# Gated linear-recurrence layer, then attention layer, on prompt and sample tokens

A Trainium2 kernel in Tile, and a series of changes to it. Each change is traced through the code, then its result is given.

`layer_a` projects 544 token columns (512 prompt, 32 sample) through weights split into a high and a low `F32R` part, and `dense` sums three products per block in PSUM over the halves in `HALF`. `pre_a` and `pre_b` prepare decay and key tiles for each of eight head pairs, and `step` carries the recurrent state through chunks of 64 tokens, alternating matmuls on `cps` and `yps` banks with vector, scalar and GpSimd work. `gn` normalises the result per head, sending its row statistics through DRAM, and the last loop of `layer_a` adds the residual, and the lines after it leave `self.hbc`, the norm factor, for `layer_b`. `layer_b` walks `PLANB`, interleaving rotated projections, score and value products and gating. The string plans fix the order of the code; the framework adds the semaphores, and `bufs`, given for a pool or for a tile, bounds how many tiles of a tag are live.

## The inputs

The reference program's inputs, by name, type and shape:

~~~text
x_prompt: float32 [1, 512, 1024]
x_sample: float32 [8, 4, 1024]
state_wkv: float32 [1, 8, 16, 64, 64]
state_shift: float32 [1, 8, 1024]
cache_kv_g0: float32 [8, 128, 2, 16, 64]
cache_kv_g1: float32 [8, 512, 2, 16, 64]
cache_kv_g2: float32 [8, 512, 2, 16, 64]
a_ln: float32 [1, 1024]
a_mu: float32 [1, 6, 1024]
a_w_in: float32 [1, 4, 1024, 1024]
a_w0: float32 [1, 1024]
a_w_lora_a: float32 [1, 1024, 64]
a_w_lora_b: float32 [1, 64, 1024]
a_a0: float32 [1, 1024]
a_a_lora_a: float32 [1, 1024, 64]
a_a_lora_b: float32 [1, 64, 1024]
a_v0: float32 [0, 1024]
a_v_lora_a: float32 [0, 1024, 32]
a_v_lora_b: float32 [0, 32, 1024]
a_k_k: float32 [1, 1024]
a_k_a: float32 [1, 1024]
a_r_k: float32 [1, 16, 64]
a_gn_w: float32 [1, 1024]
a_gn_b: float32 [1, 1024]
a_w_out: float32 [1, 1024, 1024]
kv_ln: float32 [1024]
w_kv: float32 [1024, 6144]
b_ln: float32 [1, 1024]
b_w_in: float32 [1, 1024, 4096]
b_w_out: float32 [1, 1024, 1024]
final_ln: float32 [1024]
~~~

## The kernel

This version passes the check below. Parts that the changes do not touch are left out, as marked.

~~~python
import numpy as np
import concourse.bass as bass
import concourse.tile as tile
from concourse import mybir
from contextlib import ExitStack
F32 = mybir.dt.float32
F32R = mybir.dt.float32r
AF = mybir.ActivationFunctionType
ALU = mybir.AluOpType
AX = mybir.AxisListType
PSUM = bass.MemoryType.PSUM
DRAM = bass.MemoryType.DRAM
P = 128
D = 1024
KT = 8
NP_ = 512
NS = 32
NT = NP_ + NS
HALF = ((0, 256), (256, 288))
H = 16
L = 64
NH = 10
NV = 3
NZ = 2
NM = 2
NB = 10
NX = 8
NRH = 5
NPT = 2
NPTB = 2
ENG = dict(xk="gvgvgvgv", xr="vvvvvvvv", xv="gggggggg", xz="gggggggg", kp="v", al="v", rh="v", bk="g", w="sv", mv="sv",
           uv="gg", bt="s", kt="s", pr="s", ak="s", yc="v", ye="s", bo="gg", w1="ssss", tt="s")
NPU = 2
NPD = 2
NPY = 1
BOTH = (0, 7, 8, 15, 16, 23, 24)
NQ = 4
NPC = 1
PLANB = """K00 Q00 K01 Q01 K02 Q02 k00 s00 s01 x00 V00 V01 V02 v00 t00 t01 t02 t03 z00 m00 K10 Q10 K11 Q11 K12
# ... lines 40 to 47 left out
NBH = 8
NQK = 12
NVK = 6
NCV = 3
NDB = 2
NSB = 2
NPB = 1
NMB = 2
ENGB = dict(pt="vs", vtok="s", nat="s")
NCH = 8
NR = 2
PLAN = """r0 a0 r1 b0 a1 r2 b1 T0 a2 r3 b2 a3 r4 b3 T1 r5 r6 r7 X2 X0 v0 v1 o0 o1 v2 o2
# ... lines 60 to 64 left out
GN_EPS = 64e-5
RMS_EPS = 1e-6
DEC = 0.6065306597126334
NEG = -1e30
(P_ALN, P_MU, P_W0, P_A0, P_KK, P_KA, P_RK, P_GW, P_GB, P_KVLN, P_BLN, P_FLN) = (
    0, 1, 7, 8, 9, 10, 11, 12, 13, 14, 15, 16)
NPRM = 17
MU_R, MU_K, MU_V, MU_Z, MU_W, MU_A = 1, 2, 3, 4, 5, 6
class Kern:
    def __init__(self, tc, I, O, dbg=None, stop=None):
        self.tc, self.nc, self.I, self.O = tc, tc.nc, I, O
        self.dbg_fn = dbg
        self.stop = stop
    def dbg(self, name, ap):
        if self.dbg_fn is not None:
            self.dbg_fn(self.nc, name, ap)
    def bpair(self, name):
        t = self.bp.tile([P, 2 * NT], F32R, name=name, tag="B")
        return t[:, 0:NT], t[:, NT:2 * NT]
    def H_(self, name, dt=F32, wide=False):
        t = self.hp.tile([P, 560], dt, name=name, tag="H")
        return t if wide else t[:, 0:NT]
    def eng(self, op, i=0):
        e = ENG[op] if op in ENG else ENGB[op]
        e = e[i % len(e)]
        return {"v": self.nc.vector, "g": self.nc.gpsimd, "s": self.nc.scalar}[e]
    def mv_(self, op, out, in_, i=0):
        e = self.eng(op, i)
        (e.copy if e is self.nc.scalar else e.tensor_copy)(out, in_)
    def common(self, ctx):
        tc, nc = self.tc, self.nc
        self.cp = ctx.enter_context(tc.tile_pool(name="const", bufs=1))
        self.ident = self.cp.tile([P, P], F32, name="ident")
        nc.sync.dma_start(out=self.ident, in_=self.I["cst"][:, 0:P])
        self.prm = self.cp.tile([P, NPRM, KT], F32, name="prm")
        nc.scalar.dma_start(out=self.prm, in_=self.I["prm"])
        self.ones = self.cp.tile([P, P], F32, name="ones")
        nc.vector.memset(self.ones, 1.0)
        self.epsr = self.cp.tile([P, 3], F32, name="epsr")
        self.warm = self.epsr[:, 2:3]
        nc.vector.memset(self.epsr[:, 0:1], RMS_EPS)
        nc.vector.memset(self.epsr[:, 1:2], GN_EPS)
        nc.scalar.activation(self.warm, self.epsr[:, 0:1], AF.Sqrt)
        self.dp = ctx.enter_context(tc.tile_pool(name="dscr", bufs=1, space=DRAM))
        self.wst = ctx.enter_context(tc.tile_pool(name="wst", bufs=2))
        self.bp = ctx.enter_context(tc.tile_pool(name="ba", bufs=NB))
        self.whl = ctx.enter_context(tc.tile_pool(name="whl", bufs=2))
    def load_w(self, src, gain=None):
        nc = self.nc
        st = self.wst.tile([P, KT, P], F32, name="wst", tag="wst")
        nc.sync.dma_start(out=st, in_=src)
        hi = self.whl.tile([P, KT, P], F32R, name="whi", tag="whi")
        lo = self.whl.tile([P, KT, P], F32R, name="wlo", tag="wlo")
# ... lines 118 to 127 left out
    def dense(self, w, xs, evac, both=False):
        nc = self.nc
        hi, lo = w
        def mm(ps, hf, kt):
            c0, n = HALF[hf]
            xh, xl = xs[kt]
            for i, (a, x) in enumerate(((hi, xh), (hi, xl), (lo, xh))):
                nc.tensor.matmul(ps[:, :n], lhsT=a[:, kt, :], rhs=x[:, c0:c0 + n], start=(kt == 0 and i == 0),
                                 stop=(kt == KT - 1 and i == 2))
        for hfs in (((0, 1),) if both else ((0,), (1,))):
            ps = {hf: self.pd.tile([P, 512], F32, name="dps", tag="d") for hf in hfs}
# ... lines 139 to 144 left out
    def split(self, src, name, eng=None):
        nc = self.nc
        hi, lo = self.xpair(name)
        nc.scalar.copy(hi, src)
        (eng or nc.vector).tensor_tensor(lo, src, hi.bitcast(F32), op=ALU.subtract)
        return hi, lo
    def sq_add(self, tot, x, kt, tmp, halves=False):
        for c0, n in HALF if halves else ((0, NT),):
            c = slice(c0, c0 + n)
            if kt == 0:
                self.nc.scalar.activation(tot[:, c], x[:, c], AF.Square)
            else:
                self.nc.scalar.activation(tmp[:, c], x[:, c], AF.Square)
                self.nc.vector.tensor_tensor(tot[:, c], tot[:, c], tmp[:, c], op=ALU.add)
    def rms(self, sq, psum, sp):
        nc = self.nc
        ps = psum("rsum")
        r = sp.tile([P, 6], F32, name="rtok", tag="sst", bufs=4)
        nc.vector.memset(r, 1.0)
        for b in range(5):
            n = min(P, NT - P * b)
            nc.tensor.matmul(ps[0:n, b:b + 1], lhsT=sq[:, P * b:P * b + n], rhs=self.ones[:, 0:1], start=True, stop=True)
        for c, n in ((slice(0, 4), P), (slice(4, 5), NS)):
            nc.scalar.activation(r[0:n, c], ps[0:n, c], AF.Sqrt, bias=self.epsr[0:n, 0:1], scale=1.0 / D)
        nc.vector.reciprocal(r, r)
        out = psum("rbc")
        for b in (4, 0, 1, 2, 3):
            n = min(P, NT - P * b)
            o = out[:, P * b:P * b + n] if b < 4 else ps[:, 32:64]
            nc.tensor.matmul(o, lhsT=r[0:n, b:b + 1].to_broadcast([n, P]), rhs=self.ident[0:n, 0:n], start=True,
                             stop=True)
        return out, ps[:, 32:64]
    def layer_a(self):
        tc, nc, I, O, prm = self.tc, self.nc, self.I, self.O, self.prm
        with ExitStack() as ctx:
            cp = ctx.enter_context(tc.tile_pool(name="ca", bufs=1))
            self.hp = ctx.enter_context(tc.tile_pool(name="ha", bufs=NH))
            rp = ctx.enter_context(tc.tile_pool(name="ra", bufs=NRH))
            bp = self.bp
            xp = ctx.enter_context(tc.tile_pool(name="xa", bufs=NX))
            mp = ctx.enter_context(tc.tile_pool(name="ma", bufs=NM))
            zp = ctx.enter_context(tc.tile_pool(name="za", bufs=NZ))
            np_ = ctx.enter_context(tc.tile_pool(name="na", bufs=8))
            vp = ctx.enter_context(tc.tile_pool(name="va", bufs=NV))
            sp = ctx.enter_context(tc.tile_pool(name="sa", bufs=2))
            tp = ctx.enter_context(tc.tile_pool(name="ta", bufs=1))
            self.pd = ctx.enter_context(tc.tile_pool(name="pd", bufs=NPD, space=PSUM))
            pt = ctx.enter_context(tc.tile_pool(name="pt", bufs=NPT, space=PSUM))
            pu = ctx.enter_context(tc.tile_pool(name="pu", bufs=NPU, space=PSUM))
            pc = ctx.enter_context(tc.tile_pool(name="pc", bufs=NPC, space=PSUM))
            py = ctx.enter_context(tc.tile_pool(name="py", bufs=NPY, space=PSUM))
            H_ = self.H_
            sl, sv, su, sy = self.sl, self.sv, self.su, self.sy
            scr = {n: self.dp.tile([8, P, NT], F32, name="scr_" + n) for n in "krbcm"}
            rows = [self.dp.tile([4, NP_] if i else [16, NT], F32, name=f"rows{i}") for i in range(5)]
            at = [self.dp.tile([32, 64, 64], F32, name=f"at{g}") for g in range(4)]
            tt = [self.dp.tile([32, 64, 64], F32, name=f"tt{g}") for g in range(4)]
            sa = self.dp.tile([8, 8, 16, 64], F32, name="sas")
            def B_(name):
                return bp.tile([P, 2 * NT], F32, name=name, tag="B")
            def xpair(name):
                t = xp.tile([P, 2 * NT], F32R, name=name, tag="X")
                return t[:, 0:NT], t[:, NT:2 * NT]
            self.xpair = xpair
            def pv(i, kt):
                return prm[:, i, kt:kt + 1]
            def T8(n):
                return pt.tile([P, 512], F32, name=n, tag="t")
            G8 = T8
            def U8(n):
                return pu.tile([P, 512], F32, name=n, tag="u")
            def C8(n):
                return pc.tile([P, 512], F32, name=n, tag="c")
            def R_(name):
                return rp.tile([P, NT], F32, name=name, tag="R")
            def M_(name):
                return mp.tile([P, NT], F32, name=name, tag="M")
            xt = []
            for kt in range(KT):
                t = H_("xt")
                nc.sync.dma_start(out=t, in_=I["xT"][:, kt, :])
                xt.append(t)
            ss = cp.tile([P, KT, 8], F32, name="ss")
            nc.gpsimd.dma_start(out=ss, in_=I["ssT"])
            sel = cp.tile([P, 8, 16], F32, name="sel")
            nc.gpsimd.dma_start(out=sel, in_=I["cst"][:, 512:640])
            msk = cp.tile([P, 2, 64], F32, name="msk")
            nc.gpsimd.dma_start(out=msk, in_=I["cst"][:, 128:256])
            cblk = cp.tile([P, P], F32, name="cblk")
            nc.gpsimd.dma_start(out=cblk, in_=I["cst"][:, 256:384])
            bones = cp.tile([P, P], F32, name="bones")
            nc.gpsimd.dma_start(out=bones, in_=I["cst"][:, 384:512])
            hid = cp.tile([P, NT], F32, name="hid")
            pr2 = cp.tile([P, 5, KT], F32, name="pr2")
# ... lines 239 to 242 left out
            omu = cp.tile([P, 6, KT], F32, name="omu")
            nc.vector.tensor_scalar(omu, prm[:, P_MU:P_MU + 6], -1.0, 1.0, op0=ALU.mult, op1=ALU.add)
            d0 = cp.tile([P, 520], F32, name="d0")
            nc.gpsimd.memset(d0, 1.0)
            nc.gpsimd.memset(d0.rearrange("p (a b) -> p a b", b=65)[:, :, 0:1], 0.0)
            plp = cp.tile([P, 8, 8], F32, name="plp")
            pls = cp.tile([P, 8, 40], F32, name="pls")
# ... lines 250 to 253 left out
            sh = cp.tile([P, KT, 9], F32, name="sh")
            xn = [None] * KT
            def norm(kt):
                t = xn[kt] = np_.tile([P, 560], F32, name="xn", tag="N")
                nc.gpsimd.memset(t[:, 0:1], 0.0)
                nc.gpsimd.tensor_copy(t[:, 513:521], ss[:, kt, :])
                for d, c, n, r in ((1, 0, NP_, bcs[0]), (521, NP_, NS, bcs[1])):
                    nc.vector.scalar_tensor_tensor(t[:, d:d + n], xt[kt][:, c:c + n], pv(P_ALN, kt), r,
                                                   op0=ALU.mult, op1=ALU.mult)
                nc.gpsimd.tensor_copy(sh[:, kt, 0:1], t[:, 512:513])
                nc.gpsimd.tensor_copy(sh[:, kt, 1:9], t[:, 545:553])
# ... lines 265 to 274 left out
            def mixes(s):
                return [self.split(mix(s, kt), "x", self.eng("xr", kt)) for kt in range(KT)]
            W = I["wa"]
            def proj(u, xs, t):
                def evac(hf, c0, n, ps):
                    self.mv_("pr", t[:, c0:c0 + n], ps)
                self.dense(self.load_w(W[u]), xs, evac, both=u in BOTH)
                return t
            def inv_rows(d):
                n = d.shape[0] * d.shape[1] // P
                v = d.rearrange("r n -> (r n)").rearrange("(p m) -> p m", p=P)
                t = sp.tile([P, 68], F32, name="rinv", tag="rinv", bufs=1)[:, 0:n]
                nc.sync.dma_start(out=t, in_=v)
                nc.vector.reciprocal(t, t)
                nc.sync.dma_start(out=v, in_=t)
            def row_bc(j, p):
                r = rows[j]
                t = H_("rowb")[:, 0:r.shape[1]]
                for h in range(2):
                    i = 2 * p + h if j == 0 else 2 * (p % 2) + h
                    nc.sync.dma_start(out=t[64 * h:64 * h + 64], in_=r[i:i + 1, :].to_broadcast([64, r.shape[1]]))
                return t
# ... lines 297 to 303 left out
            def kproj(p):
                t = H_("kT")
                def evac(hf, c0, n, ps):
                    self.mv_("kt", t[:, c0:c0 + n], ps)
                    sq = sp.tile([P, 288], F32, name="sqk", tag="sqk")
                    nc.scalar.activation(sq[:, :n], ps, AF.Square, scale=pv(P_KK, p))
                    nc.tensor.matmul(ssp[hf][0:16, :n], lhsT=sel[:, p, :], rhs=sq[:, :n],
                                     start=(p == 0), stop=(p == 7))
# ... lines 312 to 322 left out
            for kt in range(KT):
                m = [mix(s, kt) for s in (MU_W, MU_A)]
                for hf, (c0, n) in enumerate(HALF):
                    for j in range(2):
                        nc.tensor.matmul(hps[hf][64 * j:64 * j + 64, :n], lhsT=la[j][:, 64 * kt:64 * kt + 64],
                                         rhs=m[j][:, c0:c0 + n], start=(kt == 0), stop=(kt == KT - 1))
            for hf, (c0, n) in enumerate(HALF):
                nc.scalar.activation(hid[0:64, c0:c0 + n], hps[hf][0:64, :n], AF.Tanh)
                nc.scalar.copy(hid[64:128, c0:c0 + n], hps[hf][64:128, :n])
            for p in range(2, 8):
                kproj(p)
            rs = H_("rs")[0:16]
            for hf, (c0, n) in enumerate(HALF):
                o = rs[:, c0:c0 + n]
                nc.vector.tensor_scalar(o, ssp[hf][0:16, :n], 1e-24, None, op0=ALU.max)
                nc.scalar.activation(o, o, AF.Sqrt)
            nc.sync.dma_start(out=rows[0], in_=rs)
            inv_rows(rows[0])
            AL, RH, BK, AK = ([None] * 8 for _ in range(4))
            PRE = [None] * 8
            def pre_a(p):
# ... lines 344 to 347 left out
                lb = sp.tile([P, P], F32, name="lb", tag="lb")
                nc.sync.dma_start(out=lb, in_=I["lb"][:, p * P:(p + 1) * P])
                nrm = row_bc(0, p)
                tw, ta = H_("tw"), H_("ta")
                for j, (dst, b) in enumerate(((tw, 0), (ta, 1))):
                    for hf, (c0, n) in enumerate(HALF):
                        ps = T8("lps")
                        nc.tensor.matmul(ps[:, :n], lhsT=lb[64 * j:64 * j + 64, :],
                                         rhs=hid[64 * j:64 * j + 64, c0:c0 + n], start=True, stop=True)
                        nc.scalar.activation(dst[:, c0:c0 + n], ps[:, :n], AF.Tanh, bias=pr2[:, b, p:p + 1], scale=0.5)
                ll = H_("ll", wide=True)
                lw = ll[:, 0:520]
                lwv = lw.rearrange("p (a b) -> p a b", b=65)
                nc.gpsimd.memset(lwv[:, :, 0:1], 0.0)
                nc.gpsimd.tensor_scalar(lwv[:, :, 1:65], tw[:, 0:NP_].rearrange("p (a b) -> p a b", b=64),
                                        -0.5 * DEC, -0.5 * DEC, op0=ALU.mult, op1=ALU.add)
                nc.gpsimd.memset(ll[:, 520:528], 0.0)
                nc.gpsimd.tensor_scalar(ll[:, 528:560], tw[:, NP_:NT], -0.5 * DEC, -0.5 * DEC,
                                        op0=ALU.mult, op1=ALU.add)
                for j in range(1, 4):
# ... lines 368 to 371 left out
                nc.scalar.activation(pp, ll, AF.Exp)
                nc.scalar.activation(ip, ll, AF.Exp, scale=-1.0)
                ppv = pp[:, 0:520].rearrange("p (a b) -> p a b", b=65)
                ipv = ip[:, 0:520].rearrange("p (a b) -> p a b", b=65)
# ... lines 376 to 379 left out
            def pre_b(p):
# ... lines 381 to 388 left out
                sq = sp.tile([P, 4, NS], F32, name="sq", tag="sq")
# ... lines 390 to 395 left out
                def c64(t):
                    return t[:, 0:NP_].rearrange("p (a b) -> p a b", b=64)
# ... lines 398 to 413 left out
                sqt = sp.tile([P, P], F32, name="sqt", tag="sqt", bufs=1)
                nc.scalar.copy(sqt, ps[:, 0:P])
                nc.sync.dma_start(out=sl.rearrange("q b h c -> (q b) (h c)")[:, p * P:(p + 1) * P], in_=sqt)
                mv = sp.tile([P, 8, 2, 8], F32, name="mv", tag="mv", bufs=1)
# ... lines 418 to 426 left out
                am = sp.tile([64, P], F32, name="am", tag="am")
# ... lines 428 to 431 left out
                amt = sp.tile([64, P], F32, name="amt", tag="am")
# ... lines 433 to 460 left out
            def tinv(g):
                a = tp.tile([P, 1024], F32, name="tA", tag="T", bufs=1)
                x = tp.tile([P, 512], F32, name="tX", tag="tX", bufs=1)
# ... lines 464 to 471 left out
                tm = sp.tile([P, 144], F32, name="tT", tag="tT", bufs=1)
# ... lines 473 to 482 left out
            def tmerge(p):
                g = p // 2
                t = TT[p] = H_("TT")[:, 0:512].rearrange("p (c x) -> p c x", c=8)
                ab = sp.tile([P, 8, 32], F32, name="a21", tag="a21", bufs=1)
# ... lines 487 to 493 left out
                w1 = sp.tile([P, 2, 8, 32], F32, name="w1", tag="w1", bufs=1)
# ... lines 495 to 518 left out
            TT, WW, Y = ([None] * 8 for _ in range(3))
            QQ, MV = {}, {}
            def prechain(p):
# ... lines 522 to 536 left out
                Y[p] = np_.tile([P, 560], F32, name="Y", tag="N")[:, 0:NT]
            RA, RB = slice(0, 64), slice(64, 128)
            def feed(p, i):
# ... lines 540 to 551 left out
                qq = QQ[p, i] = sp.tile([P, 2, 2, 64], F32, name="Q", tag="Q", bufs=NQ)
# ... lines 553 to 555 left out
                mv = MV[p, i] = sp.tile([P, 2, 2, 64], F32, name="mv", tag="MV", bufs=NQ)
                v = pq[0][0:64, 256:512].rearrange("p (e h x) -> p e h x", e=2, h=2)
                self.mv_("mv", mv[RB, :, 0, :], v[:, :, 0, :])
                self.mv_("mv", mv[RA, :, 1, :], v[:, :, 1, :], 1)
                if i == 0:
                    nc.gpsimd.memset(mv[RA, 0, 0, :], 0.0)
                    nc.gpsimd.memset(mv[RB, 0, 1, :], 0.0)
                b2 = bk[:, 2 * i:2 * i + 2]
                nc.gpsimd.tensor_tensor(b2, b2, plp[:, p, 2 * i:2 * i + 2, None].to_broadcast([P, 2, P]), op=ALU.mult)
                for e in range(2):
                    nc.tensor.transpose(pq[1][:, 256 + P * e:384 + P * e], b2[:, e], self.ident)
                self.mv_("bt", b2.rearrange("p c x -> p (c x)"), pq[1][:, 256:512])
            def step(p, c2):
                uv = sp.tile([P, 2, 2, 64], F32, name="uv", tag="uv", bufs=2)
                mv, qq = MV[p, c2], QQ[p, c2]
                self.mv_("uv", uv[RB, :, 0, :], mv[RB, :, 0, :])
                self.mv_("uv", uv[RB, :, 1, :], mv[RA, :, 1, :], 1)
                ps, yp = C8("cps"), py.tile([P, 512], F32, name="yps", tag="y")
                for e in range(2):
                    c, o = 2 * c2 + e, 256 * e
                    for h in range(2):
                        nc.tensor.matmul(ps[RA, o + 64 * h:o + 64 * h + 64], lhsT=WW[p][:, e, c2, h, :],
                                         rhs=mv[:, e, h, :], start=(e == 0 and h == 0), stop=True,
                                         skip_group_check=True)
                    nc.vector.tensor_copy(uv[RA, e].rearrange("p h x -> p (h x)"), ps[RA, o:o + 128])
                    for h, r in ((0, RA), (1, RB)):
                        nc.tensor.matmul(ps[r, o + 128:o + 192], lhsT=BK[p][:, c, 64 * h:64 * h + 64],
                                         rhs=uv[:, e, h, :], start=(e == 0 and h == 1), stop=True,
                                         skip_group_check=True)
                    if c < 7:
                        nx = MV[p, c2 + e]
                        d = (nx[RA, 1 - e, 0, :], nx[RB, 1 - e, 1, :])
                    else:
                        fin = sp.tile([P, 64], F32, name="fin", tag="fin")
                        d = (fin[RA], fin[RB])
                    for h, r in ((0, RA), (1, RB)):
                        nc.vector.scalar_tensor_tensor(d[h], mv[r, e, h, :], plp[r, p, c:c + 1],
                                                       ps[r, o + 128:o + 192], op0=ALU.mult, op1=ALU.add)
                    y = 64 * e
                    for h, r in ((0, RA), (1, RB)):
                        nc.tensor.matmul(yp[r, y:y + 64], lhsT=mv[r, e, h, :], rhs=RH[p][r, c, :],
                                         start=(e == 0), stop=False, skip_group_check=True)
                    for h, r in ((0, RA), (1, RB)):
                        nc.tensor.matmul(yp[r, y:y + 64], lhsT=uv[:, e, h, :], rhs=qq[:, h, e, :],
                                         start=False, stop=True, skip_group_check=True)
                self.mv_("ye", Y[p][:, 128 * c2:128 * c2 + 128], yp[:, 0:128])
                if c2 == 3:
                    nc.sync.dma_start(out=O["wkvp"][p], in_=fin)
            def chain(j):
                p, i = j // 4, j % 4
                if i == 0:
                    feed(p, 0)
                if i < 3:
                    feed(p, i + 1)
                step(p, i)
            def bonus(p):
                t = zp.tile([P, NT], F32, name="bsum", tag="Z")
                nc.sync.dma_start(out=t, in_=scr["b"][p])
                nc.gpsimd.tensor_copy(pls[:, p, 0:32], vT[p][:, NP_:NT])
                self.eng("bo").tensor_tensor(t, t, vT[p], op=ALU.mult)
                self.eng("bo", 1).tensor_scalar(t, t, pv(P_GB, p), None, op0=ALU.add)
                nc.gpsimd.dma_start(out=scr["c"][p], in_=t)
            def sample_lanes():
                for p in range(8):
                    ps = T8("vps")
                    nc.tensor.transpose(ps[0:40, 0:P], pls[:, p, :], self.ident)
                    svt = sp.tile([40, P], F32, name="svt", tag="svt", bufs=1)
# ... lines 623 to 633 left out
                gs = sp.tile([P, 8, 8], F32, name="gs", bufs=1)
# ... lines 635 to 641 left out
                def lane(t, j):
                    return t[:, 64 * j:64 * j + 64]
                def acc(dst, a, sc):
                    nc.vector.scalar_tensor_tensor(dst, a, sc, dst, op0=ALU.mult, op1=ALU.add)
                for t in range(4):
# ... lines 647 to 656 left out
            YS = cp.tile([P, 8, NS], F32, name="YS")
            ZS = cp.tile([P, 8, NS], F32, name="ZS")
            Z = [None] * 8
            normed = set()
            def gn_sample():
                for p in range(8):
                    y = sp.tile([32, P], F32, name="yt", tag="yt", bufs=1)
# ... lines 664 to 672 left out
                sq = sp.tile([P, 288], F32, name="sqs", tag="sqk")
                nc.scalar.activation(sq[:, 0:256], ps[:, 0:256], AF.Square)
                nc.vector.tensor_copy(ys, ps[:, 0:256])
                ps = T8("ssm")
                nc.tensor.matmul(ps[:, 0:256], lhsT=bones, rhs=sq[:, 0:256], start=True, stop=True)
                sd = H_("sd")[:, 0:256]
                nc.scalar.activation(sd, ps[:, 0:256], AF.Sqrt, bias=self.epsr[:, 1:2], scale=1.0 / 64)
                nc.vector.reciprocal(sd, sd)
                nc.vector.tensor_tensor(ys, ys, sd, op=ALU.mult)
                nc.vector.tensor_tensor(YS, YS, prm[:, P_GW, :, None].to_broadcast([P, 8, NS]), op=ALU.mult)
                nc.vector.tensor_tensor(YS, YS, bv, op=ALU.add)
            def gn(g):
                normed.add(g)
                ssg = U8("ssg")
                for p in (2 * g, 2 * g + 1):
                    y = Y[p][:, 0:NP_]
                    ps = U8("cps2")
                    nc.tensor.matmul(ps, lhsT=cblk, rhs=y, start=True, stop=True)
                    sq = H_("sqg")[:, 0:NP_]
                    nc.scalar.activation(sq, ps, AF.Square)
                    self.mv_("yc", y, ps, p)
                    nc.tensor.matmul(ssg[0:4], lhsT=sel[:, p % 2, 0:4], rhs=sq, start=(p == 2 * g), stop=(p == 2 * g + 1))
                rs = H_("rs")[0:4, 0:NP_]
                nc.scalar.activation(rs, ssg[0:4], AF.Sqrt, bias=self.epsr[0:4, 1:2], scale=1.0 / 64)
                nc.sync.dma_start(out=rows[1 + g], in_=rs)
                inv_rows(rows[1 + g])
                for p in (2 * g, 2 * g + 1):
                    y = Y[p][:, 0:NP_]
                    bv = H_("bv")[:, 0:NP_]
                    nc.sync.dma_start(out=bv, in_=scr["c"][p][:, 0:NP_])
                    nrm = row_bc(1 + g, p)
                    nc.vector.tensor_tensor(y, y, nrm, op=ALU.mult)
                    nc.vector.scalar_tensor_tensor(y, y, pv(P_GW, p), bv, op0=ALU.mult, op1=ALU.add)
            def zproj(p):
                hold = p // 2 not in normed
                if hold:
                    Z[p] = zp.tile([P, NT], F32, name="zg", tag="Z")
                def evac(hf, c0, n, ps):
                    th = sp.tile([P, 288], F32, name="zth", tag="sqk")
                    t = Z[p][:, c0:c0 + n] if hold else th[:, :n]
                    nc.scalar.activation(th[:, :n], ps, AF.Tanh, scale=0.5)
                    nc.vector.scalar_tensor_tensor(t, th[:, :n], 1.0, ps, op0=ALU.add, op1=ALU.mult)
                    if hf:
# ... lines 716 to 720 left out
            def gate(p):
                if Z[p] is not None:
                    y = Y[p][:, 0:NP_]
                    nc.vector.scalar_tensor_tensor(y, y, 0.5, Z[p][:, 0:NP_], op0=ALU.mult, op1=ALU.mult)
                nc.vector.scalar_tensor_tensor(Y[p][:, NP_:NT], YS[:, p], 0.5, ZS[:, p], op0=ALU.mult, op1=ALU.mult)
            def vproj(p):
                vT[p] = proj(16 + p, xv, vp.tile([P, NT], F32, name="vT", tag="V"))
            def zmix():
                for kt in range(KT):
                    m = mix(MU_Z, kt)
                    nc.sync.dma_start(out=scr["m"][kt], in_=m)
            xr = mixes(MU_R)
            def rproj(p):
                t = proj(8 + p, xr, R_("rT"))
                if p < NR:
                    rT[p] = t
                else:
                    nc.sync.dma_start(out=scr["r"][p], in_=t)
            def xvsplit():
                for kt in range(KT):
                    xv.append(self.split(mix(MU_V, kt), "x", self.eng("xv", kt)))
            def xzsplit():
                for kt in range(KT):
                    m = M_("xm")
                    nc.sync.dma_start(out=m, in_=scr["m"][kt])
                    xz.append(self.split(m, "x", self.eng("xz", kt)))
            xv, xz = [], []
            fns = dict(r=rproj, a=pre_a, b=pre_b, T=tinv, v=vproj, P=prechain, C=chain, o=bonus, z=zproj,
                       g=gate, G=gn, X=lambda p: (xvsplit, xzsplit, zmix)[p](), S=lambda p: sample_lanes(),
                       Y=lambda p: gn_sample())
# ... lines 751 to 755 left out
            for p in range(8):
                w = self.load_w(I["wa"][32 + p])
                xr, ho = H_("xr"), H_("ho")
                nc.sync.dma_start(out=xr, in_=I["xT"][:, p, :])
                def evac(hf, c0, n, ps):
                    o = ho[:, 0:NP_].rearrange("p (r i) -> p i r", r=4)
                    nc.vector.tensor_tensor(o[:, 64 * hf:64 * hf + 64, :],
                                            ps[:, 0:256].rearrange("p (i r) -> p i r", r=4),
                                            xr[:, c0:c0 + 256].rearrange("p (i r) -> p i r", r=4), op=ALU.add)
                    if hf:
                        nc.vector.tensor_tensor(ho[:, NP_:NT], ps[:, 256:288], xr[:, NP_:NT], op=ALU.add)
                self.dense(w, gx, evac)
                nc.sync.dma_start(out=self.hs[p], in_=ho)
                hi, lo = self.bpair("hn")
                nc.scalar.copy(hi, ho)
                nc.vector.tensor_tensor(lo, ho, hi.bitcast(F32), op=ALU.subtract)
                self.xs.append((hi, lo))
                self.sq_add(sq8, ho, p, H_("sqh") if p else None)
            self.hbc = self.nbp.tile([P, NT], F32, name="hbc")
            r0, r1 = self.rms(sq8, G8, sp)
            nc.scalar.copy(self.hbc[:, 0:NP_], r0)
            nc.vector.tensor_copy(self.hbc[:, NP_:NT], r1)
    def layer_b(self):
        tc, nc, I, O, prm = self.tc, self.nc, self.I, self.O, self.prm
        with ExitStack() as ctx:
            cp = ctx.enter_context(tc.tile_pool(name="cb", bufs=1))
            self.hp = ctx.enter_context(tc.tile_pool(name="hb", bufs=NBH))
            self.xpair = self.bpair
            qk = ctx.enter_context(tc.tile_pool(name="qk", bufs=NQK))
            vk = ctx.enter_context(tc.tile_pool(name="vk", bufs=NVK))
            pq = ctx.enter_context(tc.tile_pool(name="pq", bufs=2))
            sp = ctx.enter_context(tc.tile_pool(name="sb", bufs=2))
            self.pd = ctx.enter_context(tc.tile_pool(name="pdb", bufs=NDB, space=PSUM))
            cv = ctx.enter_context(tc.tile_pool(name="cv", bufs=NCV))
            ps_ = ctx.enter_context(tc.tile_pool(name="psb", bufs=NSB, space=PSUM))
            pp_ = ctx.enter_context(tc.tile_pool(name="ppb", bufs=NPB, space=PSUM))
            po_ = ctx.enter_context(tc.tile_pool(name="pob", bufs=1, space=PSUM))
            pm_ = ctx.enter_context(tc.tile_pool(name="pmb", bufs=NMB, space=PSUM))
            H_ = self.H_
            cosn = cp.tile([P, NT], F32, name="cosn")
            sinn = cp.tile([P, NT], F32, name="sinn")
            mskn = cp.tile([P, 256], F32, name="mskn")
            mskp = cp.tile([P, 256], F32, name="mskp")
            mskl = cp.tile([P, 816], F32, name="mskl")
            mskd = cp.tile([P, 4], F32, name="mskd")
            fold = cp.tile([P, 16], F32, name="fold")
# ... lines 802 to 805 left out
            qd = cp.tile([P, 6, 256], F32, name="qd")
            nc.vector.memset(qd, 0.0)
            G = [cp.tile([P, NT], F32, name=f"G{p}") for p in range(8)]
            def load_h(kt):
                t = H_("hr")
                (nc.sync if kt % 2 else nc.scalar).dma_start(out=t, in_=self.hs[kt])
                return t
# ... lines 813 to 816 left out
            W = I["wb"]
            exn = [self.dp.tile([512, 4], F32, name=f"exn{p}") for p in range(8)]
            exp_ = [self.dp.tile([512, 4], F32, name=f"exp{p}") for p in range(8)]
            def tri(t):
                return t[:, 0:NP_].rearrange("p (i r) -> p r i", r=4)
            def rope(w, g, name):
                nat, swp = H_("nat"), H_("swp")
                def evac(hf, c0, n, ps):
                    self.mv_("nat", nat[:, c0:c0 + n], ps)
# ... lines 826 to 831 left out
                t = qk.tile([P, NT], F32, name=name, tag="qk")
# ... lines 833 to 840 left out
            def vproj(w, g, p):
# ... lines 842 to 854 left out
                ps = pm_.tile([P, 4, P], F32, name="vtp", tag="t")
                for n in range(4):
                    nc.tensor.transpose(ps[:, n], vt[:, n * P:(n + 1) * P], self.ident)
                t = vk.tile([P, 4, P], F32, name="vtok", tag="v")
                self.mv_("vtok", t, ps)
                return vt, t
            def zproj(w, p):
                zg = H_("zg")
                def evac(hf, c0, n, ps):
                    th = sp.tile([P, 288], F32, name="zth", tag="zth")
                    z = zg[:, c0:c0 + n]
                    nc.vector.tensor_tensor(z, ps, hbc[:, c0:c0 + n], op=ALU.mult)
                    nc.scalar.activation(th[:, :n], z, AF.Tanh, scale=0.5)
                    nc.vector.scalar_tensor_tensor(z, th[:, :n], 1.0, z, op0=ALU.add, op1=ALU.mult)
                self.dense(w, xs, evac)
                return zg
            def scores(st, l):
                Q, K = st["Q"], st["K"]
                stats = st["stats", l] = sp.tile([P, 4, 2, 2], F32, name=f"st{l}", tag=f"st{l}")
                for h in range(2):
                    r = slice(64 * h, 64 * h + 64)
                    if l:
                        s = self.bp.tile([P, 2 * NT], F32, name="s", tag="B")[:, 0:1024]
                        s = s.rearrange("p (b k) -> p b k", b=4)
                    else:
                        s = pq.tile([P, 4, 256], F32, name="s", tag="s")
                    st["s", l, h] = s
                    for b0 in (0, 2):
                        ps = ps_.tile([P, 2, 256], F32, name="sps", tag="s")
# ... lines 884 to 897 left out
                    nm = sp.tile([P, 4], F32, name="nm", tag="nm")
# ... lines 899 to 903 left out
            def join(st, p):
                stats = [st["stats", l] for l in range(2)]
                oth = [sp.tile([P, 4, 2, 2], F32, name=f"ot{l}", tag=f"ot{l}") for l in range(2)]
# ... lines 907 to 914 left out
                for l in range(2):
                    a, ot = stats[l], oth[l]
                    e = sp.tile([P, 2, 4, 2], F32, name=f"e{l}", tag=f"e{l}")
                    f = sp.tile([P, 2, 4, 2], F32, name=f"f{l}", tag=f"f{l}")
# ... lines 919 to 932 left out
            def attend(st, i):
                l, half, g = ((0, 1, 0), (0, 0, 0), (1, 0, 1), (1, 1, 2))[i]
                if i == 0:
                    st["o"] = po_.tile([P, 512], F32, name="ops", tag="o")
# ... lines 937 to 940 left out
                for h in range(2):
                    ps = pp_.tile([P, 4, P], F32, name="ptp", tag="p")
                    for b in range(b0, 4):
                        nc.tensor.transpose(ps[:, b], st["s", l, h][:, b, half * P:(half + 1) * P], self.ident)
                    pt = sp.tile([P, 4, P], F32, name="pt", tag="pt")
# ... lines 946 to 957 left out
            def pack_qk(p, Q):
                pp = p % 2
                for g in range(3):
                    v = qd[:, 3 * pp + g].rearrange("p (b t h) -> p t b h", t=8, h=4)
                    for hh in range(2):
                        r = slice(64 * hh, 64 * hh + 64)
                        nc.gpsimd.tensor_copy(v[r, 0:4, :, 2 * pp + hh],
                                              Q[g][r, NP_:NT].rearrange("p (t b) -> p t b", b=8))
            def pack_v(p, Vt, tk):
                pp = p % 2
                pk = sp.tile([P, 2, 3, 4, 4], F32, name="pk", tag="pk")
                for g in range(3):
                    nc.gpsimd.tensor_copy(pk[:, :, g], Vt[g][:, NP_:NT].rearrange("p (t h b) -> p h t b", t=4, h=2))
                ps = pm_.tile([P, 512], F32, name="pkp", tag="t")
# ... lines 972 to 975 left out
            def sample_scores(q, Ks, hf):
                for _ in (0,):
                    ps1 = pm_.tile([P, 512], F32, name="sc1", tag="t")
                    ps2 = pm_.tile([P, 512], F32, name="sc2", tag="t")
                    for pp in range(2):
                        for i in range(3):
                            kc = cv.tile([P, 4, 256], F32, name="kc", tag="cv")
# ... lines 983 to 1001 left out
                    s = sp.tile([P, 816], F32, name="sl", tag="sl", bufs=1)
                    st = sp.tile([P, 6], F32, name="sst", tag="sst", bufs=4)
# ... lines 1004 to 1011 left out
                    pT = sp.tile([P, 7, P], F32, name="spT", tag="spT")
                    ps1 = pm_.tile([P, 512], F32, name="st1", tag="t")
# ... lines 1014 to 1016 left out
                    ps2 = pm_.tile([P, 512], F32, name="st2", tag="t")
# ... lines 1018 to 1023 left out
            def sample_out(q, hf, pT, st, tk):
                for _ in (0,):
                    po = pm_.tile([P, 512], F32, name="spo", tag="t")
                    for i in range(6):
                        vc = cv.tile([P, 4, 256], F32, name="vc", tag="cv")
# ... lines 1029 to 1034 left out
                    dg = sp.tile([P, 4, 64], F32, name="dg", tag="dg")
# ... lines 1036 to 1039 left out
            def sample_fold(q, dgs, zgs):
                ps = pm_.tile([P, 512], F32, name="sfo", tag="t")
                for pp in range(2):
                    o = ps[:, 32 * pp:32 * pp + 32].rearrange("p (t h b) -> p t h b", t=4, h=2)
                    for hf in range(2):
                        nc.tensor.matmul(o[:, :, hf], lhsT=dgs[hf][:, 2 * pp:2 * pp + 2].rearrange("p h c -> p (h c)"),
                                         rhs=fold.rearrange("p (t b) -> p t b", t=4), start=True, stop=True)
                    nc.vector.scalar_tensor_tensor(G[2 * q + pp][:, NP_:NT], ps[:, 32 * pp:32 * pp + 32], 0.5,
                                                   zgs[pp], op0=ALU.mult, op1=ALU.mult)
            def wt(p, i):
                return self.load_w(W[p * 10 + i], P_KVLN if i < 6 else P_BLN)
            S = [dict(K=[None] * 3, Q=[None] * 3, V=[None] * 3, Vt=[None] * 3) for p in range(8)]
            SQ = [dict(zs=[None] * 2, dg=[None] * 2) for q in range(4)]
            def tok(t):
# ... lines 1054 to 1081 left out
                elif k == "v":
                    if "tk" not in SQ[q]:
                        SQ[q]["tk"] = sp.tile([48, 2, 256], F32, name="tk", tag="tk", bufs=1)
# ... lines 1085 to 1087 left out
                elif k == "z":
                    s["z"] = zproj(wt(p, 9), p)
                    zs = SQ[q]["zs"][p % 2] = sp.tile([P, NS], F32, name="zs", tag=f"zs{p % 2}")
# ... lines 1091 to 1101 left out
                def evac(hf, c0, n, ps):
                    nc.vector.tensor_tensor(G[p][:, c0:c0 + n], ps, hr[:, c0:c0 + n], op=ALU.add)
                self.dense(w, gx, evac)
                self.sq_add(sq8, G[p], p, H_("sqo") if p else None, halves=p == 7)
            fb = self.rms(sq8, lambda n: pm_.tile([P, 512], F32, name=n, tag="t"), sp)
            for p in range(8):
                y = H_("y")
                for c, r in ((slice(0, NP_), fb[0]), (slice(NP_, NT), fb[1])):
                    nc.vector.scalar_tensor_tensor(y[:, c], G[p][:, c], prm[:, P_FLN, p:p + 1], r, op0=ALU.mult,
                                                   op1=ALU.mult)
                (nc.sync if p % 2 else nc.scalar).dma_start(out=O["yT"][p], in_=y)
    def fake(self):
        nc, I = self.nc, self.I
        self.hbc = self.nbp.tile([P, NT], F32, name="hbc")
        nc.vector.memset(self.hbc, 1.0)
        self.xs = []
        for kt in range(8):
            t = self.wst.tile([P, KT, P], F32, name="fk", tag="wst").rearrange("p a b -> p (a b)")[:, 0:NT]
            nc.sync.dma_start(out=t, in_=I["xT"][:, kt, :])
            nc.sync.dma_start(out=self.hs[kt], in_=t)
            hi, lo = self.bpair("hn")
            nc.scalar.copy(hi, t)
            nc.vector.tensor_tensor(lo, t, hi.bitcast(F32), op=ALU.subtract)
            self.xs.append((hi, lo))
        f = "(r c) -> r c"
        nc.sync.dma_start(out=self.su, in_=t[:, 0:256])
        nc.sync.dma_start(out=self.sv.rearrange("a b c -> (a b c)").rearrange(f, c=512), in_=t[0:80, 0:512])
        v = self.sl.rearrange("a b c d -> (a b c d)").rearrange(f, c=512)
        for i in range(2):
            nc.sync.dma_start(out=v[128 * i:128 * i + 128], in_=t[:, 0:512])
    def new_state(self):
        tc, nc, I, O = self.tc, self.nc, self.I, self.O
        sp = self.stp
        uv = sp.tile([P, 4, 64], F32, name="su_", bufs=1)
        vv = sp.tile([P, 5, 64], F32, name="sv_", bufs=1)
        bk = sp.tile([P, 8, 64], F32, name="sk_", bufs=1)
        nc.gpsimd.dma_start(out=uv, in_=self.su.rearrange("l (t c) -> l t c", t=4))
        nc.gpsimd.dma_start(out=vv, in_=self.sv.rearrange("(t b) h c -> (b h) t c", b=8))
        nc.gpsimd.dma_start(out=bk, in_=self.sl.rearrange("q b h c -> (b h) q c")[:, 8:16, :])
        for i in range(16):
            s = sp.tile([P, 4, 64], F32, name="sS", tag="sS")
            t = sp.tile([P, 4, 64], F32, name="sT", tag="sT", bufs=1)
            nc.gpsimd.dma_start(out=s.rearrange("p a b -> p (a b)"), in_=I["stN"][:, 256 * i:256 * i + 256])
            for a, o in ((vv, 4), (uv, 0)):
                for j in range(4):
                    nc.gpsimd.tensor_tensor(t, a[:, j, 4 * i:4 * i + 4, None].to_broadcast([P, 4, 64]),
                                            bk[:, None, o + j, :].to_broadcast([P, 4, 64]), op=ALU.mult)
                    nc.gpsimd.tensor_tensor(s, s, t, op=ALU.add)
            nc.gpsimd.tensor_tensor(s, s, vv[:, None, 4, :].to_broadcast([P, 4, 64]), op=ALU.mult)
            nc.gpsimd.dma_start(out=O["wkvs"][:, 256 * i:256 * i + 256], in_=s.rearrange("p a b -> p (a b)"))
    def body(self, only_a=False, only_b=False):
        tc, nc = self.tc, self.nc
        with ExitStack() as ctx:
            self.common(ctx)
            self.hs = self.dp.tile([KT, P, NT], F32, name="hs")
            self.sl = self.dp.tile([16, 8, 16, 64], F32, name="slanes")
            self.sv = self.dp.tile([40, 16, 64], F32, name="svs")
            self.su = self.dp.tile([P, 256], F32, name="sus")
            self.sy = self.dp.tile([4, 8, 16, 64], F32, name="sys")
            self.nbp = ctx.enter_context(tc.tile_pool(name="nbp", bufs=1))
# ... lines 1162 to 1167 left out
            self.stp = ctx.enter_context(tc.tile_pool(name="nst", bufs=2))
            self.layer_b()
def prep(inp):
    f = {k: np.asarray(v) for k, v in inp.items()}
    A = {}
    x = np.concatenate([f["x_prompt"][0], np.swapaxes(f["x_sample"], 0, 1).reshape(NS, D)], 0)
    def featp(a):
        return np.ascontiguousarray(np.swapaxes(a.reshape(KT, P, -1), 0, 1))
# ... lines 1176 to 1183 left out
    def units(w):
        return w.reshape(KT, P, -1, P).transpose(2, 1, 0, 3)
# ... lines 1186 to 1188 left out
    def heads(w, o):
        return w[:, o:o + D].reshape(KT, P, 8, P).transpose(2, 1, 0, 3)
# ... lines 1191 to 1261 left out
_OUTS = {"sh": (P, KT, 9), "wkvp": (8, P, 64), "wkvs": (P, 4096), "kT": (3, 8, P, NT), "vT": (3, 8, P, NT),
         "yT": (8, P, NT)}
def finish(r):
    def seq(a):
        return a[:, 0:NP_].reshape(-1, 4, 128).transpose(2, 1, 0).reshape(NP_, -1)
    def smp(a):
        return a[:, NP_:NT].reshape(-1, 4, 8).transpose(2, 1, 0)
# ... lines 1269 to 1283 left out
def kernel(**inputs):
# ... lines 1285 to 1288 left out
    for name, a in prep(inputs).items():
        a = np.ascontiguousarray(a)
        arrays[f"in_{name}"] = a
        ins[name] = nc.dram_tensor(f"in_{name}", a.shape, mybir.dt.from_np(a.dtype), kind="ExternalInput").ap()
    for name, shape in _OUTS.items():
        outs[name] = nc.dram_tensor(f"out_{name}", shape, F32, kind="ExternalOutput").ap()
# ... lines 1295 to 1299 left out
~~~

## The check

Each version is built for the chip and then run in the instruction-level simulator with its race detector on. The run must end, and the outputs must be finite and agree with the reference within bounds. A version can fail by a data race (a PSUM bank conflict among them), a semaphore race, a deadlock, NaN or inf, wrong values, a read of memory that it has not written, or a refusal by the build. The simulator fills memory that was never written with NaN and refuses most reads of bytes that still belong to an earlier tile. Tile gives a tile its slot at its first write; tiles of one tag take their slots in the order in which the code first writes them, while other ready work may be reordered; a deadlock over slots is found when the kernel is built.

## Change 1, to the kernel above

~~~diff
--- before.py
+++ after.py
@@ -349,8 +349,8 @@
                 nc.sync.dma_start(out=lb, in_=I["lb"][:, p * P:(p + 1) * P])
                 nrm = row_bc(0, p)
                 tw, ta = H_("tw"), H_("ta")
-                for j, (dst, b) in enumerate(((tw, 0), (ta, 1))):
-                    for hf, (c0, n) in enumerate(HALF):
+                for hf, (c0, n) in enumerate(HALF):
+                    for j, (dst, b) in enumerate(((tw, 0), (ta, 1))):
                         ps = T8("lps")
                         nc.tensor.matmul(ps[:, :n], lhsT=lb[64 * j:64 * j + 64, :],
                                          rhs=hid[64 * j:64 * j + 64, c0:c0 + n], start=True, stop=True)
~~~

In `pre_a`, the loops over `HALF` and over the pair `tw`, `ta` are exchanged, so the two low-rank products alternate within each half. Two things are to be checked: whether each `lps` tile is released by its `Tanh` before tag `t` needs that slot again, and whether `tw` and `ta` still take their tag `H` slots in an order that lets every earlier holder be released.

`T8` returns `pt.tile([P, 512], F32, name=n, tag="t")` from a pool of `NPT = 2` slots. One call of `pre_a` makes four `lps` tiles. Each has one matmul with `start=True, stop=True` as its writer and one `Tanh` as its reader, and nothing between those two lines asks for a `t` slot. For its slot the third tile waits on the first `Tanh`, and the fourth on the second.

The first writes now run `tw[:, 0:256]`, `ta[:, 0:256]`, `tw[:, 256:544]`, `ta[:, 256:544]`, so tag `H` still serves `tw`, then `ta`, then `ll`. What is new is that `tw` is half written when `ta` asks for its slot. The printed readers of `tw` are two `nc.gpsimd.tensor_scalar` calls that write `ll`, whose slot follows that of `ta` in either loop order. No such reader can run before `ta` has its slot, so finishing `tw` later withholds no release. Each tile still gets its 256 + 288 = 544 columns once, with the same `bias=pr2[:, b, p:p + 1]`.

Verdict: it passes the check.

Result: the version passed the check.

## Change 2, on top of change 1

~~~diff
--- before.py
+++ after.py
@@ -28,7 +28,7 @@
 NRH = 5
 NPT = 2
 NPTB = 2
-ENG = dict(xk="gvgvgvgv", xr="vvvvvvvv", xv="gggggggg", xz="gggggggg", kp="v", al="v", rh="v", bk="g", w="sv", mv="sv",
+ENG = dict(ue="vs", xk="gvgvgvgv", xr="vvvvvvvv", xv="gggggggg", xz="gggggggg", kp="v", al="v", rh="v", bk="g", w="sv", mv="sv",
            uv="gg", bt="s", kt="s", pr="s", ak="s", yc="v", ye="s", bo="gg", w1="ssss", tt="s")
 NPU = 2
 NPD = 2
@@ -105,6 +105,7 @@
         nc.vector.memset(self.epsr[:, 0:1], RMS_EPS)
         nc.vector.memset(self.epsr[:, 1:2], GN_EPS)
         nc.scalar.activation(self.warm, self.epsr[:, 0:1], AF.Sqrt)
+        self.hid = self.cp.tile([P, NT], F32, name="hid")
         self.dp = ctx.enter_context(tc.tile_pool(name="dscr", bufs=1, space=DRAM))
         self.wst = ctx.enter_context(tc.tile_pool(name="wst", bufs=2))
         self.bp = ctx.enter_context(tc.tile_pool(name="ba", bufs=NB))
@@ -234,7 +235,7 @@
             nc.gpsimd.dma_start(out=cblk, in_=I["cst"][:, 256:384])
             bones = cp.tile([P, P], F32, name="bones")
             nc.gpsimd.dma_start(out=bones, in_=I["cst"][:, 384:512])
-            hid = cp.tile([P, NT], F32, name="hid")
+            hid = self.hid
             pr2 = cp.tile([P, 5, KT], F32, name="pr2")
             nc.vector.tensor_scalar(pr2[:, 0], prm[:, P_W0], 0.5, None, op0=ALU.mult)
             nc.vector.tensor_scalar(pr2[:, 1], prm[:, P_A0], 0.5, None, op0=ALU.mult)
@@ -572,15 +573,15 @@
                 self.mv_("uv", uv[RB, :, 1, :], mv[RA, :, 1, :], 1)
                 ps, yp = C8("cps"), py.tile([P, 512], F32, name="yps", tag="y")
                 for e in range(2):
-                    c, o = 2 * c2 + e, 256 * e
-                    for h in range(2):
-                        nc.tensor.matmul(ps[RA, o + 64 * h:o + 64 * h + 64], lhsT=WW[p][:, e, c2, h, :],
-                                         rhs=mv[:, e, h, :], start=(e == 0 and h == 0), stop=True,
-                                         skip_group_check=True)
-                    nc.vector.tensor_copy(uv[RA, e].rearrange("p h x -> p (h x)"), ps[RA, o:o + 128])
+                    c, o = 2 * c2 + e, 128 * e
                     for h, r in ((0, RA), (1, RB)):
-                        nc.tensor.matmul(ps[r, o + 128:o + 192], lhsT=BK[p][:, c, 64 * h:64 * h + 64],
-                                         rhs=uv[:, e, h, :], start=(e == 0 and h == 1), stop=True,
+                        nc.tensor.matmul(ps[r, o:o + 64], lhsT=WW[p][:, e, c2, h, :], rhs=mv[:, e, h, :],
+                                         start=(e == 0), stop=True, skip_group_check=True)
+                    for h, r in ((0, RA), (1, RB)):
+                        self.mv_("ue", uv[RA, e, h, :], ps[r, o:o + 64], h)
+                    for h, r in ((0, RA), (1, RB)):
+                        nc.tensor.matmul(ps[r, o + 64:o + 128], lhsT=BK[p][:, c, 64 * h:64 * h + 64],
+                                         rhs=uv[:, e, h, :], start=False, stop=True,
                                          skip_group_check=True)
                     if c < 7:
                         nx = MV[p, c2 + e]
@@ -590,7 +591,7 @@
                         d = (fin[RA], fin[RB])
                     for h, r in ((0, RA), (1, RB)):
                         nc.vector.scalar_tensor_tensor(d[h], mv[r, e, h, :], plp[r, p, c:c + 1],
-                                                       ps[r, o + 128:o + 192], op0=ALU.mult, op1=ALU.add)
+                                                       ps[r, o + 64:o + 128], op0=ALU.mult, op1=ALU.add)
                     y = 64 * e
                     for h, r in ((0, RA), (1, RB)):
                         nc.tensor.matmul(yp[r, y:y + 64], lhsT=mv[r, e, h, :], rhs=RH[p][r, c, :],
@@ -683,7 +684,7 @@
                 nc.vector.tensor_tensor(YS, YS, bv, op=ALU.add)
             def gn(g):
                 normed.add(g)
-                ssg = U8("ssg")
+                ssg, sqs = U8("ssg"), []
                 for p in (2 * g, 2 * g + 1):
                     y = Y[p][:, 0:NP_]
                     ps = U8("cps2")
@@ -691,10 +692,14 @@
                     sq = H_("sqg")[:, 0:NP_]
                     nc.scalar.activation(sq, ps, AF.Square)
                     self.mv_("yc", y, ps, p)
-                    nc.tensor.matmul(ssg[0:4], lhsT=sel[:, p % 2, 0:4], rhs=sq, start=(p == 2 * g), stop=(p == 2 * g + 1))
-                rs = H_("rs")[0:4, 0:NP_]
-                nc.scalar.activation(rs, ssg[0:4], AF.Sqrt, bias=self.epsr[0:4, 1:2], scale=1.0 / 64)
-                nc.sync.dma_start(out=rows[1 + g], in_=rs)
+                    sqs.append(sq)
+                rs = H_("rs")
+                for i in range(2):
+                    nc.tensor.matmul(ssg[32 * i:32 * i + 2], lhsT=sel[:, 0, 0:2], rhs=sqs[i], start=True, stop=True)
+                for i in range(2):
+                    r = slice(32 * i, 32 * i + 2)
+                    nc.scalar.activation(rs[r, 0:NP_], ssg[r], AF.Sqrt, bias=self.epsr[r, 1:2], scale=1.0 / 64)
+                    nc.sync.dma_start(out=rows[1 + g][2 * i:2 * i + 2], in_=rs[r, 0:NP_])
                 inv_rows(rows[1 + g])
                 for p in (2 * g, 2 * g + 1):
                     y = Y[p][:, 0:NP_]
@@ -771,7 +776,7 @@
                 nc.vector.tensor_tensor(lo, ho, hi.bitcast(F32), op=ALU.subtract)
                 self.xs.append((hi, lo))
                 self.sq_add(sq8, ho, p, H_("sqh") if p else None)
-            self.hbc = self.nbp.tile([P, NT], F32, name="hbc")
+            self.hbc = hid
             r0, r1 = self.rms(sq8, G8, sp)
             nc.scalar.copy(self.hbc[:, 0:NP_], r0)
             nc.vector.tensor_copy(self.hbc[:, NP_:NT], r1)
@@ -1112,7 +1117,7 @@
                 (nc.sync if p % 2 else nc.scalar).dma_start(out=O["yT"][p], in_=y)
     def fake(self):
         nc, I = self.nc, self.I
-        self.hbc = self.nbp.tile([P, NT], F32, name="hbc")
+        self.hbc = self.hid
         nc.vector.memset(self.hbc, 1.0)
         self.xs = []
         for kt in range(8):
@@ -1158,7 +1163,6 @@
             self.sv = self.dp.tile([40, 16, 64], F32, name="svs")
             self.su = self.dp.tile([P, 256], F32, name="sus")
             self.sy = self.dp.tile([4, 8, 16, 64], F32, name="sys")
-            self.nbp = ctx.enter_context(tc.tile_pool(name="nbp", bufs=1))
             if only_b:
                 self.fake()
             else:
~~~

The change repacks the `cps` columns in `step`, splits the `ssg` sums in `gn`, and lets `hid` and `hbc` share one tile in the constant pool. Two things are to be checked: whether every read of `hid` in `pre_a` precedes the writes of `hbc`, and whether the flags in `step` clear both partition halves of `ps` once, before any result there is needed.

`hid` and `self.hbc` both name `self.hid`, a tile of pool `const`, which `common` enters on the stack of `body`, so it stays open through `layer_b`. `pre_a` reads it as `rhs` in four matmuls per pair, 32 in all. The next writers are `nc.scalar.copy(self.hbc[:, 0:NP_], r0)` and `nc.vector.tensor_copy(self.hbc[:, NP_:NT], r1)`, at the end of `layer_a`. One tile means a tracked write-after-read edge from those matmuls to the copies, which replace all 512 + 32 columns.

At `e == 0` the `WW` matmuls write `ps[RA, 0:64]` and `ps[RB, 0:64]` with `start` true, on quadrants 0 and 1, then 2 and 3. By the Trainium skill's page "PSUM — Partial Sum Buffer" each clears the bank's bits on its own quadrants only, so neither undoes the other. Each `BK` product reads in `uv` what the `ue` copy took from its own half of `ps`, and the `WW` product at `e == 1` reads in `mv` the `d[h]` formed from that `BK` product. On each half the clear therefore precedes `BK` at 64:128 and `e == 1` at 128:256, and every column of 0:256 is overwritten once. The readers take `o:o + 64` and `o + 64:o + 128`, the ranges written.

Verdict: it passes the check.

Result: the version passed the check.

## Change 3, on top of change 2

~~~diff
--- before.py
+++ after.py
@@ -350,8 +350,8 @@
                 nc.sync.dma_start(out=lb, in_=I["lb"][:, p * P:(p + 1) * P])
                 nrm = row_bc(0, p)
                 tw, ta = H_("tw"), H_("ta")
-                for hf, (c0, n) in enumerate(HALF):
-                    for j, (dst, b) in enumerate(((tw, 0), (ta, 1))):
+                for j, (dst, b) in enumerate(((tw, 0), (ta, 1))):
+                    for hf, (c0, n) in enumerate(HALF):
                         ps = T8("lps")
                         nc.tensor.matmul(ps[:, :n], lhsT=lb[64 * j:64 * j + 64, :],
                                          rhs=hid[64 * j:64 * j + 64, c0:c0 + n], start=True, stop=True)
@@ -573,15 +573,15 @@
                 self.mv_("uv", uv[RB, :, 1, :], mv[RA, :, 1, :], 1)
                 ps, yp = C8("cps"), py.tile([P, 512], F32, name="yps", tag="y")
                 for e in range(2):
-                    c, o = 2 * c2 + e, 128 * e
+                    c, o = 2 * c2 + e, 256 * e
+                    for h in range(2):
+                        nc.tensor.matmul(ps[RA, o + 64 * h:o + 64 * h + 64], lhsT=WW[p][:, e, c2, h, :],
+                                         rhs=mv[:, e, h, :], start=(e == 0 and h == 0), stop=True,
+                                         skip_group_check=True)
+                    nc.vector.tensor_copy(uv[RA, e].rearrange("p h x -> p (h x)"), ps[RA, o:o + 128])
                     for h, r in ((0, RA), (1, RB)):
-                        nc.tensor.matmul(ps[r, o:o + 64], lhsT=WW[p][:, e, c2, h, :], rhs=mv[:, e, h, :],
-                                         start=(e == 0), stop=True, skip_group_check=True)
-                    for h, r in ((0, RA), (1, RB)):
-                        self.mv_("ue", uv[RA, e, h, :], ps[r, o:o + 64], h)
-                    for h, r in ((0, RA), (1, RB)):
-                        nc.tensor.matmul(ps[r, o + 64:o + 128], lhsT=BK[p][:, c, 64 * h:64 * h + 64],
-                                         rhs=uv[:, e, h, :], start=False, stop=True,
+                        nc.tensor.matmul(ps[r, o + 128:o + 192], lhsT=BK[p][:, c, 64 * h:64 * h + 64],
+                                         rhs=uv[:, e, h, :], start=(e == 0 and h == 1), stop=True,
                                          skip_group_check=True)
                     if c < 7:
                         nx = MV[p, c2 + e]
~~~

The change returns the loop order in `pre_a` and the `WW` and `BK` matmuls of `step` to their earlier form, with a column stride of 256 per `e`. Two things are to be checked: whether `tw` and `ta` are complete before their readers run, and whether the `ps` columns read by the `scalar_tensor_tensor` that forms `d[h]` are those the `BK` matmuls write.

`tw` and `ta` each receive two `Tanh` writes, columns 0:256 and 256:544, now with both halves of `tw` first. The `nc.gpsimd.tensor_scalar` calls read `tw[:, 0:NP_]`, which meets both writes, and `tw[:, NP_:NT]`, which lies in the second. They stand later in the code, and the framework makes a reader wait for every overlapping write, so `tw` is complete for them; the same tracking covers `ta`.

With `o = 256 * e` and `e == 0`, the `WW` matmuls write `ps[RA, 0:64]` and `ps[RA, 64:128]`, and the `BK` matmuls write `ps[RA, 128:192]` and `ps[RB, 128:192]`. The diff leaves the operand of `scalar_tensor_tensor` at `ps[r, o + 64:o + 128]`. For `h` 0 that is the second `WW` product, so `d[0]` adds the wrong term. This second fault comes one instruction sooner, but only a comparison of outputs could show it. For `h` 1 the operand is `ps[RB, 64:128]`, which no matmul writes in this `cps` tile. The first `step` therefore reads unwritten PSUM. A chip would add stale bank contents to the state.

Verdict: it reads memory that it has not written, or goes out of bounds.

Result: the version read memory that it had not written, or went out of bounds.

~~~text
RuntimeError: Attempt to read data for psum tensor cps_2779 (id: 111) accessed memory that's uninitialized
~~~
